# A change to a kernel

A Trainium2 kernel in Tile for eight cores. Each change is traced through the code before it is run; then its result is given, and at the end why.

## The inputs

From the reference program:

~~~python
D_MODEL = 2048
BATCH = 1
SEQ = 512
DEPTH = 1
HEAD_DIM = 128
N_HEADS = D_MODEL // HEAD_DIM
N_HEADS_A = N_HEADS // 2
N_HEADS_B = N_HEADS - N_HEADS_A
WIDTH_A = N_HEADS_A * HEAD_DIM
WIDTH_B = N_HEADS_B * HEAD_DIM
DIL_CONFIGS = ((128, 1), (512, 4), (2048, 16))
DIL_BLOCK = 128
NSA_KV_GROUPS = 2
NSA_HPG = N_HEADS_B // NSA_KV_GROUPS
KV_WIDTH_B = NSA_KV_GROUPS * HEAD_DIM
CMP_BLOCK = 32
CMP_STRIDE = 16
CMP_HIDDEN = 2 * HEAD_DIM
SEL_BLOCK = 64
SEL_TOP_N = 16
SEL_FORCED_LOCAL = 2
SEL_Q_CHUNK = 64
FORCE_BONUS = 1.0e3
WIN_SIZE = 512
WIN_BLOCK = 128
N_GATES = 3
FFN_HIDDEN = -(-(8 * D_MODEL) // (3 * 256)) * 256
RMS_EPS = 1e-6
NEG_INF = -1e30
COL_SIZES = (WIDTH_A, WIDTH_A, WIDTH_A,
             WIDTH_B,
             KV_WIDTH_B, KV_WIDTH_B,
             KV_WIDTH_B, KV_WIDTH_B,
             KV_WIDTH_B, KV_WIDTH_B,
             N_HEADS_B * N_GATES)
P_IN = sum(COL_SIZES)
kernel_name = "hybrid_dilated_nsa_swiglu_block"
def setup_float32(seed: int = 0) -> dict:
    key = jax.random.key(0)
    ks = jax.random.split(key, 20)
    f32 = jnp.float32
    nrm = lambda k, shape, fan_in: jax.random.normal(k, shape, f32) * (fan_in ** -0.5)
    gain = lambda k, shape: 1.0 + 0.02 * jax.random.normal(k, shape, f32)
    return {
        "x": jax.random.normal(ks[0], (BATCH, SEQ, D_MODEL), f32),
        "norm1_g": gain(ks[1], (DEPTH, D_MODEL)),
        "w_in": nrm(ks[2], (DEPTH, D_MODEL, P_IN), D_MODEL),
        "cmp_pe_k": 0.1 * jax.random.normal(ks[3], (DEPTH, CMP_BLOCK, HEAD_DIM), f32),
        "cmp_w1_k": nrm(ks[4], (DEPTH, CMP_BLOCK * HEAD_DIM, CMP_HIDDEN), CMP_BLOCK * HEAD_DIM),
        "cmp_w2_k": nrm(ks[5], (DEPTH, CMP_HIDDEN, HEAD_DIM), CMP_HIDDEN),
        "cmp_pe_v": 0.1 * jax.random.normal(ks[6], (DEPTH, CMP_BLOCK, HEAD_DIM), f32),
        "cmp_w1_v": nrm(ks[7], (DEPTH, CMP_BLOCK * HEAD_DIM, CMP_HIDDEN), CMP_BLOCK * HEAD_DIM),
        "cmp_w2_v": nrm(ks[8], (DEPTH, CMP_HIDDEN, HEAD_DIM), CMP_HIDDEN),
        "grp_norm_a": gain(ks[9], (DEPTH, WIDTH_A)),
        "grp_norm_b": gain(ks[10], (DEPTH, WIDTH_B)),
        "w_out": nrm(ks[11], (DEPTH, WIDTH_A + WIDTH_B, D_MODEL), WIDTH_A + WIDTH_B),
        "norm2_g": gain(ks[12], (DEPTH, D_MODEL)),
        "w_gate": nrm(ks[13], (DEPTH, D_MODEL, FFN_HIDDEN), D_MODEL),
        "w_up": nrm(ks[14], (DEPTH, D_MODEL, FFN_HIDDEN), D_MODEL),
        "w_down": nrm(ks[15], (DEPTH, FFN_HIDDEN, D_MODEL), FFN_HIDDEN),
        "final_g": gain(ks[16], (D_MODEL,)),
    }
def setup_float32(seed=0):
    import zlib
    import numpy as np
    out = dict(_drawn_inputs(seed))
    spreads = {}
    factors = {'norm1_g': 2.71,
     'cmp_pe_k': 8.0,
     'grp_norm_a': 15.389,
     'grp_norm_b': 15.802,
     'norm2_g': 5.2,
     'final_g': 8.433,
     'cmp_pe_v': 3.109}
    for name, (base, spread) in spreads.items():
        noise = np.random.default_rng([zlib.crc32(name.encode()), seed]).standard_normal(out[name].shape)
        drawn = base * np.exp(spread * noise) if base else spread * noise
        out[name] = __import__('jax').numpy.asarray(drawn.astype(out[name].dtype))
    for name, factor in factors.items():
        out[name] = (out[name] * factor).astype(out[name].dtype)
    return out
def setup_inputs():
    return {k: jnp.asarray(v).astype(jnp.bfloat16) for k, v in setup_float32(0).items()}
~~~

## The kernel

This version passes the check below.

~~~python
import numpy as np
import concourse.bass as bass
from concourse import mybir
from concourse.libnrt import (
    PhysicalAddress,
    get_dma_mask_from_physical,
    logical_to_physical_core_id,
)
BF = mybir.dt.bfloat16
F32 = mybir.dt.float32
ACTF = mybir.ActivationFunctionType
ALU = mybir.AluOpType
AX = mybir.AxisListType
S, D, HD = 512, 2048, 128
FF = 5632
FC = FF // 8
NODE = 128
NEG = -1e30
EPS = 1e-6
SCALE = 1.0 / float(np.sqrt(128.0))
C8 = ("core_a", "core_b", "hbm")
def input_shard_spec():
    return {
        "w_gate": (None, None, C8),
        "w_up": (None, None, C8),
        "w_down": (None, C8, None),
        "w_out": (None, None, C8),
        "norm2_g": (None, C8),
        "grp_norm_a": (None, C8),
        "grp_norm_b": (None, C8),
    }
def _tables():
    i = np.arange(1, 17, dtype=np.float64)
    slopes = np.exp2(-8.0 * i / 16).astype(np.float32).astype(np.float64)
    sa, sb = slopes[0::2], slopes[1::2]
    p = np.arange(128)[:, None]
    j = np.arange(512)[None, :]
    d = p + 384 - j
    mult = ((d >= 0) & (d <= 128)).astype(int) + ((d >= 0) & (d % 4 == 0)) + ((d >= 0) & (d % 16 == 0))
    lnm = np.where(mult > 0, np.log(np.maximum(mult, 1)), 0.0)
    t = np.arange(512).reshape(4, 128).T[:, :, None]
    c = np.arange(31)[None, None, :]
    rel = t - (16 * c + 31)
    out = np.zeros((8, 128, 1024 + 124), np.float32)
    for r in range(8):
        out[r, :, 0:512] = np.where(mult > 0, -sa[r] * d + lnm, NEG)
        out[r, :, 512:1024] = np.where(d >= 0, -sb[r] * d, NEG)
        out[r, :, 1024:] = np.where(rel >= 0, -sb[r] * rel, NEG).reshape(128, 124)
    return out
def _plan(node_parity, dests, count):
    phys_of = [logical_to_physical_core_id(lg, node_parity, trn_type="TRN2") for lg in range(NODE)]
    progs = {}
    for lg, ps in enumerate(phys_of):
        taken, writes = 0, []
        for rank in dests(lg % 8):
            pd = phys_of[lg - lg % 8 + rank]
            free = get_dma_mask_from_physical(ps, pd) & ~taken
            mine = [e for e in range(16) if free >> e & 1][:count]
            assert len(mine) == count
            eng = sum(1 << e for e in mine)
            taken |= eng
            writes.append((pd, eng))
        progs[ps] = (lg % 8, writes)
    return progs
def _group(rank):
    return [rank - rank % 4 + i for i in range(4)]
def _send(tc, cc, sem, dests, count, pieces_of_rank):
    plans = {}
    for arm in tc.SwitchCoreId([mybir.EngineType.Pool], n=4 * NODE):
        par = arm.node_id_4 & 1
        if par not in plans:
            plans[par] = _plan(par, dests, count)
        rank, writes = plans[par][arm.pa.phys]
        trs = []
        for pd, eng in writes:
            pa = PhysicalAddress.from_phys(pd)
            pieces = [
                ([src], [bass.Dst(dst, rid=pa.rid, pnc=pa.pnc, write_sem=sem.sem)])
                for src, dst in pieces_of_rank(rank)
            ]
            trs.append(bass.RemoteDMATransfer(dma_engine_mask=eng, pieces=pieces))
        cc.remote_dma_fused(trs)
def _group_send(tc, cc, sem, pieces_of_rank):
    _send(tc, cc, sem, _group, 4, pieces_of_rank)
def _pair_send(tc, cc, sem, flip, pieces_of_rank):
    _send(tc, cc, sem, lambda rank: [rank ^ flip], 8, pieces_of_rank)
def kernel(tc, ins, outs):
    nc = tc.nc
    out = outs[0]
    pid = nc.partition_id()
    r4 = pid % 4
    G8 = [list(range(8))]
    v, s, g, te = nc.vector, nc.scalar, nc.gpsimd, nc.tensor
    tabs_d = nc.inline_tensor(_tables(), "biastabs")
    ident_d = nc.inline_tensor(np.eye(128, dtype=np.float32), "ident32")
    bo = (np.kron(np.eye(16), np.ones((8, 8))) / D).astype(np.float32)
    sel8_d = nc.inline_tensor(np.tile(np.eye(8, dtype=np.float32), (1, 16)), "sel8")
    blk_d = nc.inline_tensor(bo, "blockones")
    with (
        tc.sbuf_pool(name="cst", bufs=1) as cst,
        tc.sbuf_pool(name="ovl", bufs=1) as ovl,
        tc.sbuf_pool(name="wk", bufs=3) as wk,
        tc.sbuf_pool(name="wp", bufs=8) as wp,
        tc.sbuf_pool(name="wn", bufs=5) as wn,
        tc.psum_pool(name="pmm", bufs=2) as pmm,
        tc.psum_pool(name="psc", bufs=2) as psc,
        tc.psum_pool(name="ptp", bufs=2) as ptp,
        tc.psum_pool(name="pac", bufs=2) as pac,
    ):
        T = lambda name, shape, dt=BF: cst.tile(shape, dt, name=name)
        O = lambda name, shape, off, dt=BF: ovl.tile(shape, dt, name=name, offset=off)
        xt = [O(f"xt{i}", [128, 1024], 40960 + 2048 * i) for i in range(4)]
        ident = T("ident", [128, 128], F32)
        identb = T("identb", [128, 128])
        ones32 = T("ones32", [128, 128], F32)
        vec1, vecs = T("vec1", [8, 128]), T("vecs", [128, 128])
        wkv, wqb, wka, wqa, wva = [O(nm, [128, 8, 256], 4096 * i) for i, nm in enumerate(("wkv", "wqb", "wka", "wqa", "wva"))]
        wvs = O("wvs", [128, 8, 134], 20480)
        tabs = T("tabs", [128, 1148], F32)
        w1k, w1v = O("w1k", [128, 8, 256], 57344), O("w1v", [128, 8, 256], 61440)
        w2k, w2v = T("w2k", [128, 2, 128]), T("w2v", [128, 2, 128])
        wo = T("wo", [128, 16, 256])
        wga = [O("wga0", [128, 4, 768], 40960)] + [T(f"wga{i}", [128, 4, 768]) for i in range(1, 4)]
        wgb = [O("wgb0", [128, 4, 640], 47104)] + [T(f"wgb{i}", [128, 4, 640]) for i in (1, 2)] + [O("wgb3", [128, 4, 640], 71680)]
        wdn = O("wdn", [128, 6, D], 0)
        xown = T("xown", [128, 4, 256])
        gf = O("gf", [128, 256], 64768)
        gf8 = O("gf8", [8, 256], 63488)
        sel8 = O("sel8", [8, 128], 64000, F32)
        sel8b = O("sel8b", [8, 128], 64512)
        blk = T("blk", [128, 128], F32)
        x2 = ins["x"][0]
        w_in = ins["w_in"][0].rearrange("(k p) c -> p k c", p=128)
        sy = nc.sync
        flow = []
        def ld(dst, src, depth=4):
            inst = sy.dma_start(out=dst, in_=src)
            if len(flow) >= depth:
                tc.add_manual_dep(
                    inst.ins,
                    flow[-depth].ins.name,
                    mybir.DependencyInfo(mybir.DependencyClass.Sync, mybir.DependencyReason.DATA),
                    reason="bounded prefetch queue",
                )
            flow.append(inst)
        hi3 = (r4 + 1) // 4
        m1, m4 = pid % 2, pid // 4
        bsel = (m1 + m4) % 2
        r2 = r4 // 2
        pr = pid // 2
        def wcol(dst, off, n, step=8):
            for k in range(0, 8, step):
                ld(dst[:, k : k + step, :], w_in[:, bass.ds(bsel * 8 + k, step), bass.ds(off, n)])
        def ldx(i):
            ld(xt[i][:], x2[128 * i : 128 * i + 128, bass.ds(bsel * 1024, 1024)])
        ldx(0)
        s.dma_start(out=ident[:], in_=ident_d[:, :])
        g.memset(vecs[:], 0.0)
        ld(vec1[:], ins["norm1_g"][0].rearrange("(k p) -> k p", p=128)[bass.ds(bsel * 8, 8), :])
        for i in range(1, 4):
            ldx(i)
        s.dma_start(out=vecs[0:2, :], in_=ins["norm2_g"][0].rearrange("(k p) -> k p", p=128))
        s.dma_start(out=vecs[2:3, :], in_=ins["grp_norm_a"][0:1, :])
        s.dma_start(out=vecs[3:4, :], in_=ins["grp_norm_b"][0:1, :])
        s.dma_start(out=vecs[32:64, :], in_=ins["cmp_pe_k"][0])
        s.dma_start(out=vecs[64:96, :], in_=ins["cmp_pe_v"][0])
        wcol(wkv, r4 * 256 + hi3 * 256 + 4096, 256, 4)
        wcol(wqb, pr * 256 + 3072, 256, 4)
        wcol(wvs[:, :, 0:128], r2 * 512 + m4 * 128 + 4864, 128)
        wcol(wvs[:, :, 128:134], pr * 6 + 5632, 6)
        wcol(wka, pr * 256 + 1024, 256, 4)
        ld(tabs[:, 512:1148], tabs_d[bass.ds(pid, 1), :, 512:1148].squeeze(0))
        wcol(wqa, pr * 256, 256, 4)
        wcol(wva, pr * 256 + 2048, 256, 4)
        for w1, nm in ((w1k, "cmp_w1_k"), (w1v, "cmp_w1_v")):
            w1d = ins[nm][0].rearrange("(l p) c -> p l c", p=128)
            for l in (0, 4):
                ld(w1[:, l : l + 4, :], w1d[:, bass.ds(r4 * 8 + l, 4), :], 3)
        ld(tabs[:, 0:512], tabs_d[bass.ds(pid, 1), :, 0:512].squeeze(0), 3)
        for w2, nm in ((w2k, "cmp_w2_k"), (w2v, "cmp_w2_v")):
            ld(w2[:], ins[nm][0].rearrange("(j p) c -> p j c", p=128), 3)
        wov = ins["w_out"][0].rearrange("(k p) c -> p k c", p=128)
        for k in (8, 12, 0, 4):
            ld(wo[:, k : k + 4, :], wov[:, k : k + 4, :], 3)
        ld(xown[:], x2.rearrange("(i p) c -> p i c", p=128)[:, :, bass.ds(pid * 256, 256)], 3)
        ld(blk[:], blk_d[:, :])
        gfv = ins["final_g"].rearrange("(f n) -> f n", f=8)
        ld(gf8[:], gfv)
        ld(sel8[:], sel8_d[:, :])
        def late_loads():
            wgv = ins["w_gate"][0].rearrange("(k p) c -> p k c", p=128)
            wuv = ins["w_up"][0].rearrange("(k p) c -> p k c", p=128)
            for k in range(0, 16, 2):
                w, m = wga[k // 4], k % 4
                ld(w[:, m : m + 2, 0:384], wgv[:, k : k + 2, 0:384], 3)
                ld(w[:, m : m + 2, 384:768], wuv[:, k : k + 2, 0:384], 3)
            for q in range(4):
                ks = slice(4 * q, 4 * q + 4)
                ld(wgb[q][:, :, 0:320], wgv[:, ks, 384:704], 2)
                ld(wgb[q][:, :, 320:384], wuv[:, ks, 640:704], 2)
                ld(wgb[q][:, :, 384:640], wuv[:, ks, 384:640], 2)
            wdv = ins["w_down"][0]
            for j in range(5):
                for c in range(0, D, 1024):
                    ld(wdn[:, j, c : c + 1024], wdv[128 * j : 128 * j + 128, c : c + 1024], 2)
            ld(wdn[0:64, 5, :], wdv[640:704, :], 2)
        v.tensor_copy(identb[:], ident[:])
        v.memset(ones32[:], 1.0)
        mhalf = T("mhalf", [128, 8], F32)
        v.memset(mhalf[:], -0.5)
        onesb = T("onesb", [128, 4])
        v.memset(onesb[:], 0.0)
        v.memset(onesb[:, 0:1], 1.0)
        v.memset(onesb[:, 3:4], 1.0)
        sel16 = T("sel16", [16, 2])
        v.tensor_copy(sel16[:, :], ident[0:16, 0:16].rearrange("p (r a) -> p a r", a=2)[:, :, 0])
        for r in range(1, 8):
            v.tensor_tensor(sel16[:], sel16[:], ident[0:16, 2 * r : 2 * r + 2], op=ALU.add)
        vps = ptp.tile([128, 1024], BF, tag="tp")
        te.transpose(vps[:, 0:8], vec1[:], identb[0:8, 0:8])
        g1c = T("g1c", [128, 8], F32)
        v.tensor_copy(g1c[:], vps[:, 0:8])
        vc = T("vc", [128, 128], F32)
        kT = [T(f"kT{t}", [128, 528]) for t in range(4)]
        vS, vW = T("vS", [128, 4, 128]), T("vW", [128, 4, 128])
        hpr = T("hpr", [128, 4, 124], F32)
        oall = [[T(f"oall{h}{a}", [128, 8, 256]) for a in range(2)] for h in range(2)]
        ssall = [T(f"ssall{h}", [16, 256]) for h in range(2)]
        hall = [T(f"hall{h}", [128, 16, 256]) for h in range(2)]
        s2all = [T(f"s2all{h}", [128, 8, 2], F32) for h in range(2)]
        hxr = [T(f"hxr{h}", [128, 2, 256]) for h in range(2)]
        prec = [oall[h][a] for h in range(2) for a in range(2)]
        fall = [hall[i // 2][:, 8 * (i % 2) : 8 * (i % 2) + 8, :] for i in range(4)]
        R = lambda name, shape, off, dt=BF: O(name, shape, 32768 + off, dt)
        rkv, rqb, rka, rqa = [R(nm, [128, 512], o) for nm, o in (("rkv", 0), ("rqb", 1024), ("rka", 3072), ("rqa", 4096))]
        rvs, rva = R("rvs", [128, 268], 2048), R("rva", [128, 4, 128], 5120)
        rssq = R("rssq", [128, 4], 2688, F32)
        pkv, pqb = O("pkv", [128, 2, 512], 49152), O("pqb", [128, 2, 512], 53760)
        pka, pqa = O("pka", [128, 2, 512], 71680), O("pqa", [128, 2, 512], 73728)
        pva = R("pva", [128, 2, 4, 128], 6144)
        pvs = O("pvs", [128, 2, 4, 67], 55808)
        pairs = [rkv, rqb, rka, rqa, rvs, rva, rssq]
        shared = pairs + kT + [vS, vW, hpr] + oall[0] + oall[1] + ssall + hall + s2all + hxr
        with tc.collective(replica_groups=G8, shared_outs=[b[:] for b in shared], sems=32) as cc:
            sems = list(cc.sems)
            def take():
                return sems.pop(0)
            def bcast(dst, src, **kw):
                sem = take()
                n = cc.remote_dma_broadcast_einops(dst, src, remote_sem=sem, **kw)
                cc.wait_inc(sem, n, acquire=[dst])
            def rsqrt_cols(dst, src, mul, n):
                tmp = wk.tile([128, 8], F32, tag="rsq")
                if mul is None:
                    v.tensor_scalar(tmp[:, 0:n], src, EPS, None, op0=ALU.add)
                else:
                    v.tensor_scalar(tmp[:, 0:n], src, mul, EPS, op0=ALU.mult, op1=ALU.add)
                g.tensor_tensor(dst, tmp[:, 0:n], mhalf[:, 0:n], op=ALU.pow)
            def bcast_cols(dst, cols, n):
                ps = ptp.tile([128, 512], F32, tag="tp")
                for i in range(n):
                    dg = wn.tile([128, 128], F32, tag="dg32")
                    v.tensor_scalar(dg[:], ident[:], cols[:, i : i + 1], None, op0=ALU.mult)
                    te.matmul(ps[:, 128 * i : 128 * i + 128], ones32[:], dg[:], start=True, stop=True)
                v.tensor_copy(dst, ps[:, 0 : 128 * n])
            xT = O("xT", [128, 8, S], 24576)
            ssq = T("ssq", [128, 4], F32)
            rstd = T("rstd", [128, 4], F32)
            rbc = T("rbc", [128, S], F32)
            junk = O("junk", [128, 1024], 65536)
            junk2 = T("junk2", [128, 256])
            kvT = O("kvT", [128, S], 52224)
            kaT, qaT, qbT = T("kaT", [128, S]), T("qaT", [128, S]), T("qbT", [128, S])
            vA = T("vA", [128, 4, 128])
            vsw = O("vsw", [128, 4, 64], 53248)
            gates = T("gates", [128, 4, 3], F32)
            def in_norm(h):
                for i in (2 * h, 2 * h + 1):
                    s.activation(junk[:], xt[i][:], ACTF.Square, accum_out=ssq[:, i : i + 1])
                    ps = ptp.tile([128, 8, 128], BF, tag="tp")
                    for k in range(8):
                        te.transpose(ps[:, k, :], xt[i][:, 128 * k : 128 * k + 128], identb[:])
                    v.tensor_tensor(
                        xT[:, :, 128 * i : 128 * i + 128], ps[:], g1c[:].unsqueeze(2).to_broadcast([128, 8, 128]), op=ALU.mult
                    )
            def pair(flip, pieces, acq):
                sem = take()
                _pair_send(tc, cc, sem, flip, pieces)
                cc.wait_inc(sem, 8, acquire=acq, expected_ns=2500)
            def send_ssq():
                pair(1, lambda rank: [(ssq[:], rssq[:])], [rssq[:]])
            def in_rsq():
                st = wk.tile([128, 4], F32, tag="ro")
                v.tensor_tensor(st[:], ssq[:], rssq[:], op=ALU.add)
                rsqrt_cols(rstd[:], st[:], 1.0 / D, 4)
            def in_bc():
                bcast_cols(rbc[:], rstd[:], 4)
            def part_mm(w, h, ms=(0, 1), ps=None):
                if ps is None:
                    ps = pmm.tile([128, 512], F32, tag="mm")
                for m in ms:
                    for k in range(8):
                        te.matmul(
                            ps[:, 256 * m : 256 * m + 256], w[:, k, 128 * m : 128 * m + 128], xT[:, k, 256 * h : 256 * h + 256],
                            start=k == 0, stop=k == 7,
                        )
                return ps[:].rearrange("p (m t) -> p m t", m=2) if 1 in ms else ps
            def part_copy(ps, part, h):
                s.copy(part[:, :, 256 * h : 256 * h + 256], ps)
            def part_scale(ps, part, h, scl=1.0):
                hs = slice(256 * h, 256 * h + 256)
                v.scalar_tensor_tensor(
                    part[:, :, hs], ps, scl, rbc[:, hs].unsqueeze(1).to_broadcast([128, 2, 256]), op0=ALU.mult, op1=ALU.mult
                )
            def own(part, m, lo, n):
                return part[:].rearrange("p m t -> p (m t)")[:, bass.ds(m * 512 + lo, n)]
            def send_kvp():
                pair(4, lambda rank: [(pkv[:, 1 - rank // 4, :], rkv[:])], [rkv[:]])
            def kv_sum():
                ps = psc.tile([128, 512], F32, tag="sc")
                v.tensor_tensor(ps[:], own(pkv, m4, 0, 512), rkv[:], op=ALU.add)
                v.tensor_tensor(kvT[:], ps[:], rbc[:], op=ALU.mult)
            def send_qb():
                pair(1, lambda rank: [(pqb[:, 1 - rank % 2, :], rqb[:])], [rqb[:]])
            def qb_sum():
                v.tensor_tensor(qbT[:], own(pqb, m1, 0, 512), rqb[:], op=ALU.add)
            def send_a(h):
                hs, hi = slice(256 * h, 256 * h + 256), slice(2 * h, 2 * h + 2)
                def pieces(rank):
                    m = 1 - rank % 2
                    return [
                        (pka[:, m, hs], rka[:, hs]),
                        (pqa[:, m, hs], rqa[:, hs]),
                        (pva[:, m, hi, :].rearrange("p i d -> p (i d)"), rva[:, hi, :].rearrange("p i d -> p (i d)")),
                    ]
                pair(1, pieces, [rka[:, hs], rqa[:, hs], rva[:, hi, :]])
            def a_sum(h):
                hs, hi = slice(256 * h, 256 * h + 256), slice(2 * h, 2 * h + 2)
                v.tensor_tensor(kaT[:, hs], own(pka, m1, 256 * h, 256), rka[:, hs], op=ALU.add)
                v.tensor_tensor(qaT[:, hs], own(pqa, m1, 256 * h, 256), rqa[:, hs], op=ALU.add)
            def va_sum(h):
                hi = slice(2 * h, 2 * h + 2)
                pv = pva[:].rearrange("p m i d -> p (m i d)")[:, bass.ds(m1 * 512 + 256 * h, 256)]
                v.tensor_tensor(
                    vA[:, hi, :].rearrange("p i d -> p (i d)"), pv, rva[:, hi, :].rearrange("p i d -> p (i d)"), op=ALU.add
                )
            def tok(h):
                ps = pmm.tile([128, 512], F32, tag="mm")
                for ii in range(2):
                    i = 2 * h + ii
                    for k in range(8):
                        te.matmul(ps[:, 134 * ii : 134 * ii + 134], xT[:, k, 128 * i : 128 * i + 128], wvs[:, k, :], start=k == 0, stop=k == 7)
                for ii in range(2):
                    i = 2 * h + ii
                    o = 134 * ii
                    s.copy(pvs[:, :, i, 0:64], ps[:, o : o + 128].rearrange("p (m c) -> p m c", m=2))
                    s.copy(pvs[:, :, i, 64:67], ps[:, o + 128 : o + 134].rearrange("p (m c) -> p m c", m=2))
            def send_vsp():
                pair(1, lambda rank: [(pvs[:, 1 - rank % 2, :, :].rearrange("p i c -> p (i c)"), rvs[:])], [rvs[:]])
            def vs_sum():
                st = wk.tile([128, 4, 67], F32, tag="vst")
                flat = st[:].rearrange("p i c -> p (i c)")
                v.tensor_tensor(flat, pvs[:].rearrange("p m i c -> p (m i c)")[:, bass.ds(m1 * 268, 268)], rvs[:], op=ALU.add)
                v.tensor_tensor(st[:], st[:], rstd[:].unsqueeze(2).to_broadcast([128, 4, 67]), op=ALU.mult)
                v.tensor_copy(vsw[:], st[:, :, 0:64])
                gt = wk.tile([128, 4, 3], F32, tag="gt")
                s.activation(gt[:], st[:, :, 64:67], ACTF.Tanh, scale=0.5)
                v.tensor_scalar(gates[:], gt[:], 0.5, 0.5, op0=ALU.mult, op1=ALU.add)
            def va(h):
                ps = pmm.tile([128, 512], F32, tag="mm")
                for ii in range(2):
                    i = 2 * h + ii
                    for k in range(8):
                        te.matmul(
                            ps[:, 256 * ii : 256 * ii + 256], xT[:, k, 128 * i : 128 * i + 128], wva[:, k, :], start=k == 0, stop=k == 7
                        )
                for ii in range(2):
                    i = 2 * h + ii
                    s.activation(
                        pva[:, :, i, :], ps[:, 256 * ii : 256 * ii + 256].rearrange("p (m d) -> p m d", m=2),
                        ACTF.Copy, scale=rstd[:, i : i + 1],
                    )
            def vec_cols():
                vps2 = ptp.tile([128, 1024], BF, tag="tp")
                te.transpose(vps2[:, 0:128], vecs[:], identb[:])
                v.tensor_copy(vc[:], vps2[:, 0:128])
            def send_kv():
                sem = take()
                _group_send(tc, cc, sem, lambda rank: [(kvT[:], kT[rank % 4][:, 0:S])])
                cc.wait_inc(sem, 16, acquire=[t[:, 0:S] for t in kT], expected_ns=2500)
            def send_vs():
                sem = take()
                def pieces(rank):
                    r = rank % 4
                    dst, c = (vS, vW)[r // 2], 64 * (r % 2)
                    return [(vsw[:, i, :], dst[:, i, c : c + 64]) for i in range(4)]
                _group_send(tc, cc, sem, pieces)
                cc.wait_inc(sem, 16, acquire=[vS[:], vW[:]], expected_ns=2500)
            kcmp = T("kcmp", [128, 31])
            vcmp = T("vcmp", [31, 128])
            hh = T("hh", [128, 2, 2, 31])
            kp = T("kp", [128, 2, 8, 31])
            def compress_pe():
                for t in range(2):
                    src = kT[t][:, bass.ds(r4 * 8, 496)].rearrange("p (c l) -> p l c", l=16)[:, 0:8, :]
                    pe = vc[:, bass.ds(r4 * 8 + 32 + 32 * t, 8)].unsqueeze(2).to_broadcast([128, 8, 31])
                    v.tensor_tensor(kp[:, t, :, :], src, pe, op=ALU.add)
            def compress1():
                ps = pac.tile([128, 512], F32, tag="acc")
                for t, w1 in enumerate((w1k, w1v)):
                    for j in range(2):
                        o = (2 * t + j) * 31
                        for l in range(8):
                            te.matmul(ps[:, o : o + 31], w1[:, l, 128 * j : 128 * j + 128], kp[:, t, l, :], start=l == 0, stop=l == 7)
                return ps
            def compress_send(ps):
                hs = O("hs", [128, 124], 70656, F32)
                v.tensor_copy(hs[:], ps[:, 0:124])
                sem = take()
                _group_send(tc, cc, sem, lambda rank: [(hs[:], hpr[:, rank % 4, :])])
                cc.wait_inc(sem, 16, acquire=[hpr[:]], expected_ns=2500)
            def compress2():
                hx = O("hx", [128, 124], 70144, F32)
                v.tensor_reduce(hx[:], hpr[:].rearrange("p r f -> p f r"), axis=AX.X, op=ALU.add)
                th = O("th", [128, 124], 71168, F32)
                s.activation(th[:], hx[:], ACTF.Tanh, scale=0.5)
                return hx, th
            def compress3(hx, th):
                v.tensor_scalar(th[:], th[:], 0.5, 0.5, op0=ALU.mult, op1=ALU.add)
                v.tensor_tensor(hh[:].rearrange("p t j c -> p (t j c)"), hx[:], th[:], op=ALU.mult)
                ps = pac.tile([128, 512], F32, tag="acc")
                for j in range(2):
                    te.matmul(ps[:, 0:31], w2k[:, j, :], hh[:, 0, j, :], start=j == 0, stop=j == 1)
                for j in range(2):
                    te.matmul(ps[0:31, 128:256], hh[:, 1, j, :], w2v[:, j, :], start=j == 0, stop=j == 1)
                s.copy(kcmp[:], ps[:, 0:31])
                s.copy(vcmp[:], ps[0:31, 128:256])
            def score_of(kind, i):
                qs = slice(128 * i, 128 * i + 128)
                if kind == "C":
                    return 31, qbT[:, qs], kcmp[:], tabs[:, 1024 + 31 * i : 1055 + 31 * i], gates[:, i, 0:1]
                n = 128 * (i + 1)
                qT, kk, t0, gate = {
                    "A": (qaT, kaT, 0, None),
                    "S": (qbT, kT[2], 512, gates[:, i, 1:2]),
                    "W": (qbT, kT[3], 512, gates[:, i, 2:3]),
                }[kind]
                t0 += 384 - 128 * i
                return n, qT[:, qs], kk[:, 0:n], tabs[:, t0 : t0 + n], gate
            def Sc(items):
                sps = psc.tile([128, 512], F32, tag="sc")
                rs = wk.tile([128, 4], F32, tag="rs", name="rs", bufs=8)
                o, todo, sts = 0, [], []
                for kind, i in items:
                    n, q, k, tab, gate = score_of(kind, i)
                    te.matmul(sps[:, o : o + n], q, k, start=True, stop=True)
                    todo.append((kind, i, n, sps[:, o : o + n], tab, gate))
                    o += n
                for x, (kind, i, n, sp, tab, gate) in enumerate(todo):
                    sb = wk.tile([128, n], F32, tag="sb", name="sb") if n > 31 else wn.tile([128, n], F32, tag="sbs", name="sbs")
                    nm = wn.tile([128, 1], F32, tag="nm")
                    v.tensor_tensor_reduce(sb[:], sp, tab, -1.0, 1e20 if kind == "C" else 3e38, ALU.add, ALU.min, nm[:])
                    pb = wn.tile([128, n], BF, tag="pb", name="pb", bufs=7) if n > 31 else wn.tile([128, n], BF, tag="pbs", name="pbs")
                    s.activation(pb[:], sb[:], ACTF.Exp, bias=nm[:], scale=-1.0, accum_out=rs[:, x : x + 1])
                    sts.append([kind, i, n, pb, gate])
                return [rs, sts]
            def Dg(grp):
                rs, sts = grp
                m = len(sts)
                if sts[0][0] == "C":
                    v.tensor_scalar(rs[:, 0:m], rs[:, 0:m], 1e-30, None, op0=ALU.max)
                ri = wk.tile([128, 4], F32, tag="ri", name="ri", bufs=8)
                v.reciprocal(ri[:, 0:m], rs[:, 0:m])
                for x, st in enumerate(sts):
                    dg = wp.tile([128, 128], BF, tag="dgb")
                    if st[4] is None:
                        v.tensor_scalar(dg[:], identb[:], ri[:, x : x + 1], None, op0=ALU.mult)
                    else:
                        v.tensor_scalar(dg[:], identb[:], ri[:, x : x + 1], st[4], op0=ALU.mult, op1=ALU.mult)
                    st.append(dg)
            def P(grp):
                pt = ptp.tile([128, 512], F32, tag="tp")
                ptb = wp.tile([128, 512], BF, tag="ptb")
                o = 0
                rows = 128
                for st in grp[1]:
                    kind, i, n, pb, gate, dg = st
                    if kind == "C":
                        rows, n = 31, 128
                        te.matmul(pt[0:31, o : o + 128], pb[:], dg[:], start=True, stop=True)
                    else:
                        for kb in range(i + 1):
                            te.matmul(
                                pt[:, o + 128 * kb : o + 128 * kb + 128], pb[:, 128 * kb : 128 * kb + 128], dg[:], start=True, stop=True
                            )
                    st.append(ptb[0:rows, o : o + n])
                    o += n
                return ptb[0:rows, 0:o], pt[0:rows, 0:o]
            def Pa(grp):
                d, x = P(grp)
                s.copy(d, x)
            def Pv(grp):
                d, x = P(grp)
                v.tensor_copy(d, x)
            def V(sts, defer=False):
                ops = pac.tile([128, 512], F32, tag="acc")
                o = ops[:, 0:128]
                mm = []
                for kind, i, n, pb, gate, dg, ptb in sts:
                    if kind == "C":
                        mm.append((vcmp[:], ptb))
                    else:
                        vt = {"A": vA, "S": vS, "W": vW}[kind]
                        for kb in range(i + 1):
                            mm.append((vt[:, kb, :], ptb[:, 128 * kb : 128 * kb + 128]))
                for j, (l, r) in enumerate(mm):
                    te.matmul(o, l, r, start=j == 0, stop=j == len(mm) - 1)
                kind, i = sts[0][0:2]
                h, a = i // 2, 0 if kind == "A" else 1
                cs = slice(128 * (i % 2), 128 * (i % 2) + 128)
                def evac():
                    s.activation(osq[h][a][:, cs], o, ACTF.Square)
                    v.tensor_scalar(osend[h][a][:, cs], o, vc[:, 2 + a : 3 + a], None, op0=ALU.mult)
                if defer:
                    return evac
                evac()
            hres = [O(f"hres{h}", [128, 2, 256], 65536, F32) for h in range(2)]
            osend = [[O(f"osend{h}{a}", [128, 256], 52224 + 1024 * h + 512 * a) for a in range(2)] for h in range(2)]
            sssend = [T(f"sssend{h}", [2, 256]) for h in range(2)]
            hsend = [O(f"hsend{h}", [128, 2, 256], 54272 + 1024 * h) for h in range(2)]
            s2send = [T(f"s2send{h}", [128, 2], F32) for h in range(2)]
            osq = [[O(f"osq{h}{a}", [128, 256], 56320 + 512 * a) for a in range(2)] for h in range(2)]
            def send_o(h, a):
                bcast(oall[h][a][:], osend[h][a][:], repeat="R p f -> S p R f")
            def send_ss(h):
                ps = pac.tile([128, 512], F32, tag="acc")
                for a in range(2):
                    te.matmul(ps[0:2, 0:256], onesb[:, 2 * a : 2 * a + 2], osq[h][a][:], start=a == 0, stop=a == 1)
                s.copy(sssend[h][:], ps[0:2, 0:256])
                bcast(ssall[h][:], sssend[h][:], repeat="R a f -> S (R a) f")
            def out_rsq(h):
                pss = psc.tile([128, 512], F32, tag="sc")
                for ii in range(2):
                    cs = slice(128 * ii, 128 * ii + 128)
                    te.matmul(pss[:, 2 * ii : 2 * ii + 2], ssall[h][:, cs], sel16[:], start=True, stop=True)
                ro = wk.tile([128, 4], F32, tag="ro")
                rsqrt_cols(ro[:], pss[:, 0:4], 1.0 / 1024, 4)
                return ro
            def out_mm(h, a):
                ps = pmm.tile([128, 512], F32, tag="mm")
                for ii in range(2):
                    cs = slice(128 * ii, 128 * ii + 128)
                    po = ps[:, 256 * ii : 256 * ii + 256]
                    for r in range(8):
                        te.matmul(po, oall[h][a][:, r, cs], wo[:, 8 * a + r, :], start=r == 0, stop=r == 7)
                return ps
            def out_b(h, a, ps, ro):
                for ii in range(2):
                    i = 2 * h + ii
                    v.scalar_tensor_tensor(
                        hres[h][:, ii, :], ps[:, 256 * ii : 256 * ii + 256], ro[:, 2 * ii + a : 2 * ii + a + 1], xown[:, i, :],
                        op0=ALU.mult, op1=ALU.add,
                    )
            def out_a(h, a, ps, ro):
                hb = O(f"hb{h}", [128, 2, 256], 67584 + 1024 * h)
                for ii in range(2):
                    v.scalar_tensor_tensor(
                        hb[:, ii, :], ps[:, 256 * ii : 256 * ii + 256], ro[:, 2 * ii + a : 2 * ii + a + 1], hres[h][:, ii, :],
                        op0=ALU.mult, op1=ALU.add,
                    )
                return hb
            def out_send(h, hb):
                pt = ptp.tile([128, 2, 2, 128], BF, tag="tp")
                for ii in range(2):
                    for j in range(2):
                        te.transpose(pt[:, j, ii, :], hb[:, ii, 128 * j : 128 * j + 128], identb[:])
                for j in range(2):
                    v.tensor_scalar(hsend[h][:, j, :], pt[:, j, :, :].rearrange("p a b -> p (a b)"), vc[:, j : j + 1], None, op0=ALU.mult)
                bcast(hall[h][:].rearrange("p (r a) f -> p r a f", a=2), hsend[h][:], repeat="R p a f -> S p R a f")
                for ii in range(2):
                    s.activation(junk2[:], hb[:, ii, :], ACTF.Square, accum_out=s2send[h][:, ii : ii + 1])
                bcast(s2all[h][:], s2send[h][:], repeat="R p a -> S p R a")
                bcast(hxr[h][:], hb[:], rearrange="R (S p) i n -> S (p R) i n", sizes={"S": 8, "p": 16})
            actT = O("actT", [128, 6, S], 57344)
            rbt = [None, None]
            def ffn_norm(h):
                s2 = wk.tile([128, 2], F32, tag="s2")
                v.tensor_reduce(s2[:], s2all[h][:].rearrange("p r a -> p a r"), axis=AX.X, op=ALU.add)
                r2 = wk.tile([128, 2], F32, tag="r2")
                rsqrt_cols(r2[:], s2[:], 1.0 / D, 2)
                return r2
            def ffn_bc(h, r2):
                rbt[h] = O(f"rb{h}", [128, 256], 69632 + 1024 * h, F32)
                bcast_cols(rbt[h][:], r2, 2)
            def ffn_half(h):
                hs = slice(256 * h, 256 * h + 256)
                def proj(w4, c0):
                    ps = pmm.tile([128, 512], F32, tag="mm")
                    for k in range(16):
                        te.matmul(ps[:, 0:256], w4[k // 4][:, k % 4, c0 : c0 + 128], hall[h][:, k, :], start=k == 0, stop=k == 15)
                    return ps
                def gate_of(pg, n):
                    gg = wk.tile([128, 256], F32, tag="sb", name="gg")
                    v.tensor_tensor(gg[0:n, :], pg[0:n, 0:256], rbt[h][0:n, :], op=ALU.mult)
                    sg = wk.tile([128, 256], F32, tag="pb", name="sg")
                    s.activation(sg[0:n, :], gg[0:n, :], ACTF.Tanh, scale=0.5)
                    v.scalar_tensor_tensor(gg[0:n, :], sg[0:n, :], 1.0, gg[0:n, :], op0=ALU.add, op1=ALU.mult)
                    return gg
                def act_of(gg, pu, j, n):
                    uu = wp.tile([128, 256], F32, tag="ptb", name="uu")
                    v.scalar_tensor_tensor(uu[0:n, :], pu, 0.5, rbt[h][0:n, :], op0=ALU.mult, op1=ALU.mult)
                    v.tensor_tensor(actT[0:n, j, hs], gg[0:n, :], uu[0:n, :], op=ALU.mult)
                def tile_j(j, r2=None):
                    if j == 5:
                        pg = proj(wgb, 256)
                        gg = gate_of(pg, 64)
                        act_of(gg, pg[64:128, 0:256], 5, 64)
                        return
                    w4, g0, u0 = (wga, 128 * j, 384 + 128 * j) if j < 3 else (wgb, 128 * j - 384, 128 * j)
                    pg = proj(w4, g0)
                    if r2 is not None:
                        ffn_bc(h, r2)
                    gg = gate_of(pg, 128)
                    pu = proj(w4, u0)
                    act_of(gg, pu[:, 0:256], j, 128)
                return tile_j
            def down_cols(i, cs):
                if 0 in cs:
                    pbs[i] = O(f"pbuf{i}", [128, D], 24576 + 4096 * i)
                pb = pbs[i]
                for c in cs:
                    ps = pmm.tile([128, 512], F32, tag="mm")
                    for k in range(6):
                        kk = 128 if k < 5 else 64
                        te.matmul(
                            ps[:], actT[0:kk, k, 128 * i : 128 * i + 128], wdn[0:kk, k, 512 * c : 512 * c + 512],
                            start=k == 0, stop=k == 5,
                        )
                    if c % 2:
                        s.copy(pb[:, 512 * c : 512 * c + 512], ps[:])
                    else:
                        v.tensor_copy(pb[:, 512 * c : 512 * c + 512], ps[:])
            def down_send(i):
                pb = pbs[i]
                bcast(prec[i][:], pb[:], rearrange="R (S p) (f n) -> S (p f) R n", sizes={"S": 8, "p": 16, "f": 8})
            def fin_sum(i):
                ps = psc.tile([128, 512], F32, tag="sc")
                te.matmul(ps[:, 0:256], identb[:], hxr[i // 2][:, i % 2, :], start=True, stop=False)
                for r in range(8):
                    te.matmul(ps[:, 0:256], identb[:], prec[i][:, r, :], start=False, stop=r == 7)
                sq = wk.tile([128, 1], F32, tag="sq")
                s.activation(junk2[:], ps[:, 0:256], ACTF.Square, accum_out=sq[:])
                return ps, sq
            def fin_rms(ps, sq):
                p1 = pac.tile([128, 512], F32, tag="acc")
                te.matmul(p1[:, 0:1], blk[:], sq[:], start=True, stop=True)
                rf = wk.tile([128, 1], F32, tag="rf")
                rsqrt_cols(rf[:], p1[:, 0:1], None, 1)
                return ps, rf
            def fin_out(i, ps, rf):
                fs = O(f"fs{i}", [128, 256], 52224 + 512 * i)
                v.scalar_tensor_tensor(fs[:], ps[:, 0:256], rf[:], gf[:], op0=ALU.mult, op1=ALU.mult)
                bcast(fall[i], fs[:], repeat="R p n -> S p R n")
                ov = out[0, 128 * i : 128 * i + 128, :].rearrange("(r t) (f n) -> t f r n", t=16, f=8)
                sy.dma_start(out=ov, in_=fall[i])
            pbs = {}
            def final_gain():
                gps = ptp.tile([128, 512], F32, tag="tp")
                te.matmul(gps[:, 0:256], sel8b[:], gf8[:], start=True, stop=True)
                v.tensor_copy(gf[:], gps[:, 0:256])
            ET = mybir.EngineType
            with tc.manual_schedule(engines={ET.PE, ET.DVE, ET.Activation, ET.Pool}):
                warm = wk.tile([128, 4], F32, tag="ro")
                s.activation(warm[:], mhalf[:, 0:4], ACTF.Square)
                in_norm(0)
                in_norm(1)
                send_ssq()
                kv0 = part_mm(wkv, 0)
                part_copy(kv0, pkv, 0)
                kv1 = part_mm(wkv, 1)
                part_copy(kv1, pkv, 1)
                in_rsq()
                send_kvp()
                in_bc()
                qb0 = part_mm(wqb, 0)
                part_scale(qb0, pqb, 0, SCALE)
                kv_sum()
                qb1 = part_mm(wqb, 1)
                part_scale(qb1, pqb, 1, SCALE)
                send_kv()
                send_qb()
                vec_cols()
                ka0 = part_mm(wka, 0)
                part_scale(ka0, pka, 0)
                qa0 = part_mm(wqa, 0)
                part_scale(qa0, pqa, 0, SCALE)
                qb_sum()
                compress_pe()
                b0 = Sc([("S", 0), ("W", 0)])
                b1 = Sc([("S", 1), ("W", 1)])
                cps = compress1()
                compress_send(cps)
                va(0)
                send_a(0)
                tok(0)
                hx, th = compress2()
                tok(1)
                send_vsp()
                compress3(hx, th)
                ka1 = part_mm(wka, 1, (0,))
                cc_ = Sc([("C", i) for i in range(4)])
                a_sum(0)
                va_sum(0)
                a01 = Sc([("A", 0), ("A", 1)])
                ka1 = part_mm(wka, 1, (1,), ka1)
                vs_sum()
                send_vs()
                Dg(a01)
                Pa(a01)
                Dg(b0)
                Dg(b1)
                a0, a1 = [[x] for x in a01[1]]
                V(a0)
                V(a1)
                send_o(0, 0)
                Pa(b0)
                Pa(b1)
                Dg(cc_)
                qa1 = part_mm(wqa, 1)
                Pa(cc_)
                cm = cc_[1]
                V(b0[1] + [cm[0]])
                V(b1[1] + [cm[1]])
                send_o(0, 1)
                send_ss(0)
                part_scale(ka1, pka, 1)
                part_scale(qa1, pqa, 1, SCALE)
                va(1)
                send_a(1)
                s2 = Sc([("S", 2)])
                w2_ = Sc([("W", 2)])
                Dg(s2)
                Dg(w2_)
                s3 = Sc([("S", 3)])
                w3 = Sc([("W", 3)])
                psa = out_mm(0, 0)
                Pa(s2)
                Pv(w2_)
                Dg(s3)
                Dg(w3)
                v2 = V(s2[1] + w2_[1] + [cm[2]], True)
                Pa(s3)
                Pa(w3)
                ro = out_rsq(0)
                psb = out_mm(0, 1)
                v2()
                out_b(0, 0, psa, ro)
                hb = out_a(0, 1, psb, ro)
                v3 = V(s3[1] + w3[1] + [cm[3]], True)
                out_send(0, hb)
                a_sum(1)
                va_sum(1)
                v3()
                send_o(1, 1)
                late_loads()
                a2 = Sc([("A", 2)])
                a3 = Sc([("A", 3)])
                Dg(a2)
                Dg(a3)
                Pa(a2)
                Pv(a3)
                V(a2[1])
                V(a3[1])
                send_o(1, 0)
                send_ss(1)
                v.tensor_copy(sel8b[:], sel8[:])
                final_gain()
                r2a = ffn_norm(0)
                gu = ffn_half(0)
                gu(0, r2a)
                gu(1)
                ro = out_rsq(1)
                psb = out_mm(1, 1)
                psa = out_mm(1, 0)
                out_b(1, 1, psb, ro)
                hb = out_a(1, 0, psa, ro)
                gu(2)
                out_send(1, hb)
                gu(3)
                gu(4)
                r2b = ffn_norm(1)
                gu(5)
                gu = ffn_half(1)
                gu(0, r2b)
                for j in range(1, 6):
                    gu(j)
                down_cols(0, (0, 1, 2, 3))
                down_send(0)
                st = None
                for i in range(1, 4):
                    down_cols(i, (0,))
                    if st:
                        fin_out(i - 2, *st)
                    down_cols(i, (1, 2))
                    st = fin_sum(i - 1)
                    down_cols(i, (3,))
                    down_send(i)
                    st = fin_rms(*st)
                fin_out(2, *st)
                fin_out(3, *fin_rms(*fin_sum(3)))
~~~

## The check

Each version is built for the chip and then run in the instruction-level simulator with its race detector on. The run must end, and the outputs must be finite and agree with the reference within bounds. A version can fail by a data race, a semaphore race, a deadlock, NaN or inf, wrong values, a read of memory that it has not written, or a refusal by the build. The simulator fills memory that was never written with NaN and refuses most reads of bytes that still belong to an earlier tile. Tile gives a tile its slot at its first write; tiles of one tag take their slots in the order in which the code first writes them, while other ready work may be reordered; a deadlock over slots is found when the kernel is built.

## Change 1, to the kernel above

~~~diff
--- before.py
+++ after.py
@@ -152,23 +152,26 @@
             for k in range(0, 8, step):
                 ld(dst[:, k : k + step, :], w_in[:, bass.ds(bsel * 8 + k, step), bass.ds(off, n)])
         def ldx(i):
-            ld(xt[i][:], x2[128 * i : 128 * i + 128, bass.ds(bsel * 1024, 1024)])
+            flow.append((sy, s)[i % 2].dma_start(out=xt[i][:], in_=x2[128 * i : 128 * i + 128, bass.ds(bsel * 1024, 1024)]))
         ldx(0)
         s.dma_start(out=ident[:], in_=ident_d[:, :])
+        wb = O("wb", [128, 512], 57344)
+        g.memset(wb[:], 0.0)
         g.memset(vecs[:], 0.0)
-        ld(vec1[:], ins["norm1_g"][0].rearrange("(k p) -> k p", p=128)[bass.ds(bsel * 8, 8), :])
-        for i in range(1, 4):
-            ldx(i)
-        s.dma_start(out=vecs[0:2, :], in_=ins["norm2_g"][0].rearrange("(k p) -> k p", p=128))
-        s.dma_start(out=vecs[2:3, :], in_=ins["grp_norm_a"][0:1, :])
-        s.dma_start(out=vecs[3:4, :], in_=ins["grp_norm_b"][0:1, :])
-        s.dma_start(out=vecs[32:64, :], in_=ins["cmp_pe_k"][0])
-        s.dma_start(out=vecs[64:96, :], in_=ins["cmp_pe_v"][0])
+        ldx(1)
+        sy.dma_start(out=vec1[:], in_=ins["norm1_g"][0].rearrange("(k p) -> k p", p=128)[bass.ds(bsel * 8, 8), :])
+        ldx(2)
+        ldx(3)
         wcol(wkv, r4 * 256 + hi3 * 256 + 4096, 256, 4)
         wcol(wqb, pr * 256 + 3072, 256, 4)
         wcol(wvs[:, :, 0:128], r2 * 512 + m4 * 128 + 4864, 128)
         wcol(wvs[:, :, 128:134], pr * 6 + 5632, 6)
+        sy.dma_start(out=vecs[32:64, :], in_=ins["cmp_pe_k"][0])
+        sy.dma_start(out=vecs[64:96, :], in_=ins["cmp_pe_v"][0])
         wcol(wka, pr * 256 + 1024, 256, 4)
+        sy.dma_start(out=vecs[0:2, :], in_=ins["norm2_g"][0].rearrange("(k p) -> k p", p=128))
+        sy.dma_start(out=vecs[2:3, :], in_=ins["grp_norm_a"][0:1, :])
+        sy.dma_start(out=vecs[3:4, :], in_=ins["grp_norm_b"][0:1, :])
         ld(tabs[:, 512:1148], tabs_d[bass.ds(pid, 1), :, 512:1148].squeeze(0))
         wcol(wqa, pr * 256, 256, 4)
         wcol(wva, pr * 256 + 2048, 256, 4)
@@ -274,12 +277,18 @@
             vA = T("vA", [128, 4, 128])
             vsw = O("vsw", [128, 4, 64], 53248)
             gates = T("gates", [128, 4, 3], F32)
+            def heat(n):
+                ps = psc.tile([128, 512], F32, tag="sc")
+                for _ in range(n):
+                    te.matmul(ps[:], wb[:, 0:128], wb[:], start=True, stop=True)
             def in_norm(h):
                 for i in (2 * h, 2 * h + 1):
                     s.activation(junk[:], xt[i][:], ACTF.Square, accum_out=ssq[:, i : i + 1])
                     ps = ptp.tile([128, 8, 128], BF, tag="tp")
                     for k in range(8):
                         te.transpose(ps[:, k, :], xt[i][:, 128 * k : 128 * k + 128], identb[:])
+                    if i < 3:
+                        heat(1)
                     v.tensor_tensor(
                         xT[:, :, 128 * i : 128 * i + 128], ps[:], g1c[:].unsqueeze(2).to_broadcast([128, 8, 128]), op=ALU.mult
                     )
@@ -471,9 +480,13 @@
                     v.tensor_scalar(rs[:, 0:m], rs[:, 0:m], 1e-30, None, op0=ALU.max)
                 ri = wk.tile([128, 4], F32, tag="ri", name="ri", bufs=8)
                 v.reciprocal(ri[:, 0:m], rs[:, 0:m])
+                if sts[0][0] == "C":
+                    v.tensor_tensor(ri[:, 0:m], ri[:, 0:m], gates[:, :, 0], op=ALU.mult)
                 for x, st in enumerate(sts):
                     dg = wp.tile([128, 128], BF, tag="dgb")
-                    if st[4] is None:
+                    if st[0] == "C":
+                        s.activation(dg[:], identb[:], ACTF.Copy, scale=ri[:, x : x + 1])
+                    elif st[4] is None:
                         v.tensor_scalar(dg[:], identb[:], ri[:, x : x + 1], None, op0=ALU.mult)
                     else:
                         v.tensor_scalar(dg[:], identb[:], ri[:, x : x + 1], st[4], op0=ALU.mult, op1=ALU.mult)
@@ -672,6 +685,7 @@
             with tc.manual_schedule(engines={ET.PE, ET.DVE, ET.Activation, ET.Pool}):
                 warm = wk.tile([128, 4], F32, tag="ro")
                 s.activation(warm[:], mhalf[:, 0:4], ACTF.Square)
+                heat(8)
                 in_norm(0)
                 in_norm(1)
                 send_ssq()
@@ -694,46 +708,46 @@
                 part_scale(ka0, pka, 0)
                 qa0 = part_mm(wqa, 0)
                 part_scale(qa0, pqa, 0, SCALE)
-                qb_sum()
+                va(0)
+                send_a(0)
                 compress_pe()
-                b0 = Sc([("S", 0), ("W", 0)])
-                b1 = Sc([("S", 1), ("W", 1)])
                 cps = compress1()
                 compress_send(cps)
-                va(0)
-                send_a(0)
                 tok(0)
-                hx, th = compress2()
                 tok(1)
                 send_vsp()
-                compress3(hx, th)
-                ka1 = part_mm(wka, 1, (0,))
-                cc_ = Sc([("C", i) for i in range(4)])
+                qb_sum()
+                b0 = Sc([("S", 0), ("W", 0)])
                 a_sum(0)
                 va_sum(0)
                 a01 = Sc([("A", 0), ("A", 1)])
+                b1 = Sc([("S", 1), ("W", 1)])
+                hx, th = compress2()
+                ka1 = part_mm(wka, 1, (0,))
+                Dg(a01)
+                compress3(hx, th)
+                Pa(a01)
+                cc_ = Sc([("C", i) for i in range(4)])
                 ka1 = part_mm(wka, 1, (1,), ka1)
-                vs_sum()
-                send_vs()
-                Dg(a01)
-                Pa(a01)
-                Dg(b0)
-                Dg(b1)
                 a0, a1 = [[x] for x in a01[1]]
                 V(a0)
                 V(a1)
                 send_o(0, 0)
+                vs_sum()
+                send_vs()
+                Dg(b0)
+                Dg(b1)
+                Dg(cc_)
                 Pa(b0)
                 Pa(b1)
-                Dg(cc_)
+                Pa(cc_)
+                part_scale(ka1, pka, 1)
                 qa1 = part_mm(wqa, 1)
-                Pa(cc_)
                 cm = cc_[1]
                 V(b0[1] + [cm[0]])
                 V(b1[1] + [cm[1]])
                 send_o(0, 1)
                 send_ss(0)
-                part_scale(ka1, pka, 1)
                 part_scale(qa1, pqa, 1, SCALE)
                 va(1)
                 send_a(1)
@@ -743,25 +757,25 @@
                 Dg(w2_)
                 s3 = Sc([("S", 3)])
                 w3 = Sc([("W", 3)])
+                Dg(s3)
+                Dg(w3)
                 psa = out_mm(0, 0)
                 Pa(s2)
                 Pv(w2_)
-                Dg(s3)
-                Dg(w3)
-                v2 = V(s2[1] + w2_[1] + [cm[2]], True)
                 Pa(s3)
-                Pa(w3)
+                Pv(w3)
                 ro = out_rsq(0)
                 psb = out_mm(0, 1)
-                v2()
+                v2 = V(s2[1] + w2_[1] + [cm[2]], True)
                 out_b(0, 0, psa, ro)
                 hb = out_a(0, 1, psb, ro)
                 v3 = V(s3[1] + w3[1] + [cm[3]], True)
                 out_send(0, hb)
+                v2()
+                v3()
+                send_o(1, 1)
                 a_sum(1)
                 va_sum(1)
-                v3()
-                send_o(1, 1)
                 late_loads()
                 a2 = Sc([("A", 2)])
                 a3 = Sc([("A", 3)])
~~~

### Trace

1. Hunks, in order.
   - Loads: `ldx` alternates the `sy` and `s` queues and appends to `flow`; new `wb` [128,512] BF at overlay 57344; loads into `vec1` and `vecs` move.
   - `heat(n)`: matmuls from `wb` into a "sc" tile, called with 8 and then 1 for i = 0, 1, 2.
   - `Dg`: for kind "C", `ri` is multiplied by `gates[:, :, 0]` and ACT scales `identb`.
   - First schedule hunk: `va(0)`/`send_a(0)` come earlier; `qb_sum`, the `Sc` groups and `compress2/3` are reordered.
   - Same hunk: `vs_sum`/`send_vs` now follow `V(a0)`, `V(a1)` and `send_o(0, 0)`; `Dg(cc_)` and `part_scale(ka1...)` move.
   - Second schedule hunk: `Dg(s3)`, `Dg(w3)`, `v2`, `v3`, `send_o(1, 1)` and `a_sum(1)` are reordered.

2. `wb`: 512 × 2 = 1024 bytes, 57344 to 58368, under `w1k` (57344 to 61440). `g.memset(wb[:], 0.0)` writes all of it before `heat(8)`. `w1k`'s first write is an `ld` on the `sy` queue, so that load must wait for the heat of i = 2. Could that queue then hold something the heats need? They follow `xt[0..2]`, `vec1` and `ident`, all issued before `w1k` in code. No cycle.

3. Heat tile: [128,512] F32 is 2048 bytes, one bank, written with N = 512, `start=True`. Nobody reads it; "sc" has 2 slots, and each frees when its matmuls end. `kv_sum` takes the next slot. Operands are bf16 in SBUF with K = M = 128. Legal.

4. `vecs`: `g.memset(vecs[:], 0.0)` is issued before every DMA into it, and rows 0:2, 2:3, 3:4, 32:64 and 64:96 are all loaded before `vec_cols` in code order. Tile sees these writes, so the transpose waits for them.

5. `Dg(cc_)`: `rs[:, 0:4]` and `gates[:, :, 0]` are both [128,4] F32 in SBUF. `gates` is written by `vs_sum`, which still precedes `Dg(cc_)`. The [128,1] F32 `scale` pointer is a legal ACT operand. Arithmetic: gate/rs per row, as before.

6. Slots.
   - pb (7): b0, a01, b1 use 6 before `Pa(a01)`; `Pa(b0)` and `Pa(b1)` free the rest before s2.
   - dgb (8): a01 takes 0, 1; b0 2, 3; b1 4, 5; cc 6, 7, 0, 1. Slots 0 and 1 were freed by `Pa(a01)`'s matmuls, earlier in every order.
   - ptb (8): a01, b0, b1, cc, s2, w2, s3, w3 are exactly 8, and a01 is already freed by `V(a0)` and `V(a1)`.
   - acc (2): cps 0, compress3 1, a0 0, a1 1, b0 0, b1 1, ss 0, v2 1, v3 0, and a2 takes 1 after `v2()`. No block there.

7. Overlay regions against the moved calls.
   - `qb_sum` moves later and reads `pqb` (53760 to 55808). The next owners there are `osend11` and `hsend`, first written much later.
   - `vsw` (53248 to 53760) is next owned by `osend10`, first written at `V(a2)`. Later than `send_vs`.
   - `osend00` and `osend01` (52224 to 53248) replace `kvT`, last read by `send_kv`, which is earlier.

8. `pvs = O("pvs", [128, 2, 4, 67], 55808)`: 2 × 4 × 67 × 2 = 1072 bytes, so 55808 to 56880. `osq = ... O(f"osq{h}{a}", [128, 256], 56320 + 512 * a)`: `osq[0][0]` is 56320 to 56832, `osq[0][1]` 56832 to 57344. The two regions overlap from 56320 to 56880.
   In the old order `vs_sum()`, which holds the last read of `pvs`, preceded `V(a0)`. In the new order `V(a0)` runs first, and its `evac` does `s.activation(osq[h][a][:, cs], o, ACTF.Square)` with h = 0, a = 0, which is the first write of `osq[0][0]`. Question: can that write get its bytes?

9. `pvs` is released only after all its accessors, including the DVE read in `vs_sum`: `v.tensor_tensor(flat, pvs[:]..., rvs[:], op=ALU.add)`. So Square on ACT waits for that DVE instruction.
   Inside `tc.manual_schedule(engines={ET.PE, ET.DVE, ET.Activation, ET.Pool})` DVE keeps code order, so `vs_sum` stands behind `v.tensor_scalar(osend[h][a][:, cs], o, vc[:, 2 + a : 3 + a], ...)` of `V(a0)` and of `V(a1)`.

10. Does that `tensor_scalar` need Square? Both read `o = ops[:, 0:128]`, one PSUM bank, 128 partitions. The Trainium skill's PSUM page states that ScalarE and VectorE accesses to one bank and quadrant collide, reads against reads included. Tile serializes any same-bank pair of two engines within a tensor. Square comes first in code, so `tensor_scalar` waits for Square.
    The ring: Square (ACT) waits for the `pvs` release; the release waits for `vs_sum`'s add (DVE); that add stands behind `tensor_scalar` of `V(a0)` (DVE); `tensor_scalar` waits for Square. It does not open.
    If reads of one bank were left unordered, DVE would pass on to `vs_sum`, free `pvs`, and the ring would vanish; the serialization rule speaks against that.

11. Remaining places. `late_loads` still follows `a_sum(1)`, so `wgb3` (71680 to 76800) does not precede the last reads of `pka` and `pqa`. `osq[1][1]` is first written at `v2()`, after `send_ss(0)` read `osq[0][1]`. `hs` (70656 to 71152), `hx` (70144 to 70640) and `th` (71168 to 71664) are mutually disjoint. The number of `take()` calls is unchanged.

12. Weighing: the one fault found is the moved `vs_sum`, which leaves `pvs` alive when `osq[0][0]` claims its bytes. It does not depend on timing, since both engine orders are fixed. A deadlock over slots found at the build is the forecast; the remaining doubt is whether two reads of one bank are really ordered.

Verdict before the run: it deadlocks (chance of passing: 14 in 100).

### Result

The version deadlocked.

~~~text
concourse.bass_interp.DeadlockException: Deadlock detected!
Tile osq00_292 (needed by I-4305, InstActivation from kernel.py::535) is waiting for a slot of tag 'offset=56320 bytes=512 bufs=1 align_bytes=32' of pool 'ovl' (bufs=1); live tiles on the bytes of that tag's free slots: pvs_259.
Tile wgb3_156 (needed by I-5639, InstDMACopy from kernel.py::137) is waiting for a slot of tag 'offset=71680 bytes=5120 bufs=1 align_bytes=32' of pool 'ovl' (bufs=1); live tiles on the bytes of that tag's free slots: pka_256, pqa_257.
If tiles on the same bytes must be live at the same time, give one of them other bytes, for example with offset= or a larger ring window.
Core 0, ins I-4306, InstTensorScalarPtr from kernel.py::536 deadlocked waiting for instruction I-4305, InstActivation from kernel.py::535 to complete in instruction I-4306
Core 0, ins I-4310, InstActivation from kernel.py::535 deadlocked waiting for instruction I-4305, InstActivation from kernel.py::535 to start in instruction I-4310
Core 0, ins I-4311, InstTensorScalarPtr from kernel.py::536 deadlocked waiting for instruction I-4310, InstActivation from kernel.py::535 to complete in instruction I-4311
Core 0, ins I-4311, InstTensorScalarPtr from kernel.py::536 deadlocked waiting for instruction I-4306, InstTensorScalarPtr from kernel.py::536 to start in instruction I-4311
Core 0, ins I-4312, InstRemoteDMABroadcastHostgenTriggerAnt from kernel.py::253 deadlocked waiting for instruction I-4311, InstTensorScalarPtr from kernel.py::536 to complete in instruction I-4312
Core 0, ins I-4312, InstRemoteDMABroadcastHostgenTriggerAnt from kernel.py::253 deadlocked waiting for instruction I-4306, InstTensorScalarPtr from kernel.py::536 to complete in instruction I-4312
Core 0, ins I-4313, InstRemoteWaitInc from kernel.py::254 deadlocked waiting for instruction I-4312, InstRemoteDMABroadcastHostgenTriggerAnt from kernel.py::253 to complete in instruction I-4313
[cut]
~~~

## Trying a fix

Steps 8 to 10 found it: `osq00_292` for Square I-4305 (line 535) waits on `pvs_259`, and I-4306 (536) waits for I-4305 ahead of the moved `vs_sum`. The cut message's `wgb3_156` only awaits `a_sum(1)`. Moving `osq` frees both its halves from `pvs` and keeps the new order.

~~~diff
--- before.py
+++ after.py
@@ -543,5 +543,5 @@
             hsend = [O(f"hsend{h}", [128, 2, 256], 54272 + 1024 * h) for h in range(2)]
             s2send = [T(f"s2send{h}", [128, 2], F32) for h in range(2)]
-            osq = [[O(f"osq{h}{a}", [128, 256], 56320 + 512 * a) for a in range(2)] for h in range(2)]
+            osq = [[O(f"osq{h}{a}", [128, 256], 68608 + 512 * a) for a in range(2)] for h in range(2)]
             def send_o(h, a):
                 bcast(oall[h][a][:], osend[h][a][:], repeat="R p f -> S p R f")
~~~

At 68608 to 69632 `osq` shares bytes only with `hb1`, first written by `out_a(1, 0, ...)` after `send_ss(1)` has read the squares. `hb0` ends at 68608 and `rb0` starts at 69632, so `pvs` no longer blocks Square and the total does not grow. The acc, dgb, ptb and pb counts close in the new order. The remaining risk is a race or second deadlock that the build never reached. Chance of passing: 88 in 100.

The patched version passed the check.

The run confirms that new bytes for `osq` suffice, with the change's new order kept whole; it was not run on a chip. The patch cures the fault. `hb1` now shares bytes with `osq`, so its first write follows the reads in `send_ss(1)`. No second fault showed, and no other place needs mending. "`wgb3_156` only awaits `a_sum(1)`" is too narrow: `send_a(1)` also reads `pka` and `pqa`.

## Why change 1 failed

The rule that decides: the first write of an overlay tile waits for the last use of the tiles written earlier on its bytes, and an engine in `manual_schedule` cannot pass a waiting instruction to reach that last use. The first half is Tile's placement rule, the second the fixed engine order; the message shows that the two reads of `o` are ordered. Before the change, `vs_sum()` ahead of `V(a0)` protected the overlap.

On a chip. The build stops while the instructions are being ordered, so no program exists and nothing reaches a chip.

The trace in hindsight. Steps 8 to 10 decided it, and they hold: the byte overlap, the DVE order and the wait of `tensor_scalar` on Square. The doubt left in steps 10 and 12, whether two reads of one bank are ordered, is settled by the message: the second waits for the first to complete.

Step 11's statement that `late_loads` still follows `a_sum(1)` stands. The patched version leaves `wgb3`, `pka` and `pqa` where they were and passes, so the `wgb3` line was a follow-on and not a second fault. No step rested on left-out lines.

To carry over. When a change moves the last reader of an overlay buffer later on a manually ordered engine, list every tile on its bytes that is first written after the buffer. Check that the reader does not stand behind that first write, either by the fixed order of an engine or through waits between engines, such as the wait between two reads of one PSUM bank.
